# A change to a kernel

A Trainium2 kernel in raw Bass. Each change is traced through the code before it is run; then its result is given, and at the end why.

## The inputs

From the reference program:

~~~python
D_MODEL = 2048
BATCH = 1
SEQ = 512
DEPTH = 2
DEC_BATCH = 8
DEC_SEQ = 16
PAST_LEN = 128
CHUNK = 64
N_A_LAYERS = DEPTH // 2
N_B_LAYERS = DEPTH - N_A_LAYERS
MIX_WIDTH = (3 * D_MODEL) // 4
MEM_WIDTH = D_MODEL // 4
MEM_HEADS = 4
MEM_HEAD_DIM = MEM_WIDTH // MEM_HEADS
N_MEM = 256
SSM_GROUP = 16
SSM_GROUPS = MIX_WIDTH // SSM_GROUP
SSM_STATE = 64
SB_HEAD_DIM = 128
SB_HEADS = MIX_WIDTH // SB_HEAD_DIM
SB_BLOCK = 128
IN_WIDTH = 2 * MIX_WIDTH + 2 * MEM_WIDTH
OUT_WIDTH = MIX_WIDTH + MEM_WIDTH
EPS = 1e-6
DT_MIN = 1e-3
DT_MAX = 1e-1
kernel_name = 'yoco_s5_stickbreaking_stream_step'
~~~

The reference program's inputs, by name, type and shape:

~~~text
x_prompt: float32 [1, 512, 2048]
x_sample: float32 [8, 16, 2048]
cache_k: float32 [8, 128, 12, 128]
cache_v: float32 [8, 128, 12, 128]
cache_mem_k: float32 [2, 8, 256, 4, 128]
cache_mem_v: float32 [2, 8, 256, 4, 128]
state_ssm: float32 [1, 8, 96, 64, 2]
mem_prompt: float32 [1, 256, 2048]
w_in_a: float32 [1, 2048, 4096]
w_out_a: float32 [1, 2048, 2048]
g_pre_a: float32 [1, 2048]
g_post_a: float32 [1, 2048]
ssm_lam_re: float32 [1, 96, 64]
ssm_lam_im: float32 [1, 96, 64]
ssm_log_dt: float32 [1, 96]
ssm_b_re: float32 [1, 96, 64, 16]
ssm_b_im: float32 [1, 96, 64, 16]
ssm_c_re: float32 [1, 96, 16, 64]
ssm_c_im: float32 [1, 96, 16, 64]
ssm_d: float32 [1, 96, 16]
w_glu: float32 [1, 1536, 1536]
b_glu: float32 [1, 1536]
g_kv: float32 [2048]
w_kv: float32 [2048, 3072]
w_in_b: float32 [1, 2048, 4096]
w_out_b: float32 [1, 2048, 2048]
g_pre_b: float32 [1, 2048]
g_post_b: float32 [1, 2048]
w_mem_k: float32 [2, 2048, 512]
w_mem_v: float32 [2, 2048, 512]
~~~

## The kernel

This version passes the check below. Parts that the changes do not touch are left out, as marked.

~~~python
from contextlib import ExitStack
import math
import concourse.bass as bass
from concourse import mybir
F32 = mybir.dt.float32
F32R = mybir.dt.float32r
I32 = mybir.dt.int32
ALU = mybir.AluOpType
ACT = mybir.ActivationFunctionType
AX = mybir.AxisListType
ds = bass.ds
P = 128
D = 2048
KT = D // P
SEQ, NB, DSEQ = 512, 8, 16
NT = SEQ // P + 1
TOK = NT * P
HALF = TOK // 2
MIX, MEMW = 1536, 512
MIXB = MIX // P
NBLK = (2 * MIX + 2 * MEMW) // P
MH, NM = 4, 256
# ... lines 23 to 25 left out
G, ST, GH = 96, 64, 16
PAIRS = G // 2
STEPS = 8
NC = TOK // STEPS
PC = SEQ // STEPS
JB = 8
BATCHES = PAIRS // JB
# ... lines 33 to 46 left out
        self.eng, self.sem, self.n, self.start = eng, sem, 0, None
# ... lines 48 to 62 left out
def build(nc, io, out, scr):
    with ExitStack() as ctx:
        def sb(name, shape, dt=F32):
            return ctx.enter_context(nc.sbuf_tensor(name, shape, dt))
        def sem(name):
            return ctx.enter_context(nc.semaphore(name))
# ... lines 69 to 74 left out
        ident, tri, ones = sb("ident", [P, P]), sb("tri", [P, P]), sb("ones", [P, P])
# ... lines 76 to 78 left out
        FN = 22688
        FA = sb("FA", [P, FN])
        PS = ctx.enter_context(nc.psum_tensor("PS", [P, 8, 512], F32))
        def place(shapes, at=0):
            views = []
            for shape in shapes:
                n = int(math.prod(shape))
                v = FA[:, at:at + n]
                names = "abcde"[:len(shape)]
                if len(shape) > 1:
                    v = v.rearrange("p (" + " ".join(names) + ") -> p " + " ".join(names),
                                    **{names[k]: shape[k] for k in range(len(shape))})
                views.append(v)
                at += n
            assert at <= FN, at
            return views
# ... lines 95 to 99 left out
        at = 0
# ... lines 101 to 124 left out
        def split_high(eng, ph, U, k):
            slot = k % RING
            eng.wait_ge(s_ld[slot], (U - slot) * (16 // RING) + 16)
            if ph.gcol is None:
                n = ph.kts * ph.cw
                eng.activation(WH[:, slot, 0:n], RAW[:, slot, 0:n], ACT.Copy).then_inc(s_wh, 1)
# ... lines 131 to 176 left out
        s_zero = sem("zeros_set")
        s_trig, s_sin, s_pw = sem("angles_ready"), sem("sines_ready"), sem("powers_ready")
        s_pwp = sem("powers_complete")
        ROW, JUNK, ROW_ = place([(2, D), (D,), (2, D)])
        OUTROW, GB, JUNK2, ss4, RES_, RES4, DIAGS = place([(NT, D), (D,), (RW,), (2, NT, 4), (D,), (D,), (2, P)], at=2 * D)
        XROW5, = place([(D,)], at=FN - D)
        MEMROWS = [ROW[:, 0], ROW[:, 1]]
# ... lines 184 to 190 stand in the diff
            if t < NT - 1:
                return io["x_prompt"][0, P * t:P * t + P, :]
            return io["x_sample"].rearrange("b i d -> (b i) d")
        VROW = JUNK[:, 0:P]
        PRM = TMP[:, 0:384].rearrange("p (a m) -> p a m", a=3)
        PRL, DRW, PRD = TMP[:, 384:386], TMP[:, 400:416], TMP[:, 512:640]
        CPF = CP.rearrange("p a b c d -> p (a b c d)")
        WV = BVT
        KST = BVT[:, :].rearrange("p (x j c) -> p x j c", x=4, j=JB)
        YS = W[:, :, :, :].rearrange("p r j c -> p (r j) c")
# ... lines 201 to 206 left out
        s_V, s_Ve = sem("v_products"), sem("v_copied")
        s_kd, s_kde, s_kst, s_tz = sem("lags_product"), sem("lags_copied"), sem("lags_stored"), sem("tz_loaded")
        s_hp, s_fs, s_fT, s_fTe, s_fst = sem("states_ready"), sem("finals_ready"), sem("finals_turned"), sem("finals_copied"), sem("finals_stored")
        s_y, s_ye, s_yst = sem("y_products"), sem("y_ready"), sem("y_stored")
        def prime_ssm(pool):
            for k, (s, n) in enumerate(((s_ye, 3), (s_y, 3), (s_wvT, 1), (s_kd, 1), (s_cp, 1), (s_hp, 1), (s_cT, 1),
# ... lines 213 to 289 left out
        def complex_product(eng, mine, dst, a, b, t, ready=None):
# ... lines 291 to 299 left out
            if ready is not None:
                tt(dst[1], dst[1], t, ALU.add).then_inc(ready, 1)
# ... lines 302 to 322 left out
        def ssm_pool(pool, i):
            pool.wait_ge(s_cT, i + 1)
            pool.wait_ge(s_memset, 1)
            for q in range(2):
                for j, name in enumerate(("ssm_c_re", "ssm_c_im")):
                    src = io[name][0].rearrange("(x j q) h p -> x q j h p", q=2, j=JB)[ds(i, 1), q].rearrange("o j h p -> (o j) h p")
                    pool.dma_start(CR[:, j, q * ST:q * ST + ST], src).then_inc(s_crd, 16)
# ... lines 330 to 335 left out
        def ssm_products(dve, mine, i):
# ... lines 337 to 346 left out
            def output_products():
# ... lines 348 to 362 left out
                dve.tensor_tensor(CP[:, 1], CP[:, 1], t, ALU.subtract).then_inc(s_cp, 1)
                dve.wait_ge(s_cp, i + 2)
            return input_products, output_products
        def ssm_pe(pe, ph, i):
            def turn_c():
                pe.wait_ge(s_crd, i * 80 + 80)
                pe.wait_ge(s_ye, i * 3 + 3)
                for k in range(2):
                    pe.transpose(PS[:, 4, k * P:k * P + P], CR[:, k, :], ident[:])
                for k in range(2):
                    ins = pe.transpose(PS[:, 4, 256 + 64 * k:320 + 64 * k],
                                       SR[0:64, :].rearrange("b (m r) -> b r m", r=2)[:, k, :], ident[0:64, 0:64])
                ins.then_inc(s_cT, 1)
            def turn_bv():
# ... lines 377 to 379 left out
                for x in range(4):
                    for j in range(4):
                        r, jj = x // 2, 4 * (x % 2) + j
                        ins = pe.transpose(PS[:, 4 + x, j * P:j * P + P], BV[:, r, jj].rearrange("p s h -> p (s h)"), ident[:])
                ins.then_inc(s_wvT, 1)
            def products_v(part):
# ... lines 386 to 411 stand in the diff
                pe.wait_ge(s_kde, i + 2)
                for g in range(2 * JB):
                    o = PS[:, 4 + g // 6, (g % 6) * NC:(g % 6 + 1) * NC]
                    pe.matmul(o, TZ[:, g, :], U[:, g, :], start=(g % 6 == 0), stop=False, skip_group_check=True)
                pe.wait_ge(s_hp, i + 2)
                for j in range(JB):
                    o = PS[:, 4 + j // 3, (j % 3) * 2 * NC:(j % 3 + 1) * 2 * NC].rearrange("p (q c) -> p q c", q=2)
                    for r in range(2):
                        ins = pe.matmul(o, CP[:, r, j, 1:9].rearrange("p k h -> p (k h)"), HPZ[:, r, :, j, :],
                                        start=False, stop=(r == 1), skip_group_check=True)
# ... lines 422 to 424 left out
                for r in range(2):
                    ins = pe.transpose(PS[0:72, 7, r * P:r * P + P], FS[:, r].rearrange("p b j -> p (b j)"), ident[:])
# ... lines 427 to 435 left out
        def ssm_act(act, mine, i):
            def early():
# ... lines 438 to 441 left out
                act.activation(CTH[:, P:2 * P], PS[:, 4, P:2 * P], ACT.Copy, scale=-1.0)
                act.activation(CTH[:, 2 * P:384], PS[:, 4, 2 * P:384], ACT.Copy).then_inc(s_cTe, 1)
            def second():
                act.wait_ge(s_zero, 3)
                act.wait_ge(s_bv, i + 2)
                act.wait_ge(s_kd, i + 1)
                for q in range(2):
                    r = slice(q * ST, q * ST + ST)
                    ins = act.activation(BB[r, :, :, q, :], BV[r, :, :, STEPS - 1, :], ACT.Copy)
# ... lines 451 to 454 left out
                src = scr["in_a"][ds(i * 2, 2)].rearrange("m (g h) (s c) -> s h (m g) c", h=GH, s=STEPS)
                for s in range(STEPS):
                    act.dma_start(U[s * GH:s * GH + GH, :, :], src[s]).then_inc(s_u, 16)
            def copy_wv():
                act.wait_ge(s_wvT, i + 2)
                for x in range(4):
                    act.activation(WV[:, x * 512:(x + 1) * 512], PS[:, 4 + x, :], ACT.Copy).then_inc(s_wve, 1)
            def copy_v():
                for part in range(2):
# ... lines 464 to 480 stand in the diff
                act.wait_ge(s_y, i * 3 + 3)
                src = scr["lags"].rearrange("(x g) h m -> x h g m", g=2 * JB)[ds(i, 1)].rearrange("o h g m -> (o h) g m")
                for s in range(STEPS):
                    act.dma_start(TZ[s * GH:s * GH + GH, :, s * GH:P], src[:, :, 0:P - s * GH]).then_inc(s_tz, 16)
            def late():
                act.wait_ge(s_fT, i + 2)
                act.wait_ge(s_fst, i * 32 + 32)
                act.activation(FO[0:72, :].rearrange("b (m r) -> b r m", r=2),
                               PS[0:72, 7, 0:2 * P].rearrange("b (r m) -> b r m", r=2), ACT.Copy).then_inc(s_fTe, 1)
                act.wait_ge(s_fTe, i + 2)
                dst = out["ssm_sample"][0].rearrange("b (x j q) p r -> x b j (q p r)", q=2, j=JB)[ds(i, 1)].rearrange("o b j f -> (o b) j f")
                act.dma_start(dst, FO[0:64, :]).then_inc(s_fst, 16)
                dst = out["ssm_prompt"][0, 0].rearrange("(x j q) p r -> x j (q p r)", q=2, j=JB)[ds(i, 1)].rearrange("o j f -> (o j) f")
                act.dma_start(dst, FO[64:72, :]).then_inc(s_fst, 16)
                act.wait_ge(s_ye, i * 3 + 6)
                dst = scr["y"].rearrange("(x g) h (t c) -> x t h g c", g=2 * JB, t=STEPS)[ds(i, 1)].rearrange("o t h g c -> (o t) h g c")
                for t in range(STEPS):
                    act.dma_start(dst[t], YS[t * GH:t * GH + GH, :, :]).then_inc(s_yst, 16)
            return [early, second, copy_wv, copy_v, lags, spread_lags, None, None, late]
        def ssm_dve(dve, mine, i):
# ... lines 501 to 527 left out
            def first():
                dve.wait_ge(s_Ve, i * 2 + 2)
# ... lines 530 to 537 left out
            def fourth():
# ... lines 539 to 557 left out
                dve.wait_ge(s_zero, 3)
# ... lines 559 to 572 left out
                dve.tensor_tensor(YS, U[:], DTS[:].unsqueeze(2).broadcast_to([P, 2 * JB, NC]), ALU.mult).then_inc(s_fs, 1)
                dve.wait_ge(s_fs, i + 1)
            def late():
                for x, n in ((0, 6), (1, 6), (2, 4)):
                    dve.wait_ge(s_y, i * 3 + 4 + x)
                    o = YS[:, 6 * x:6 * x + n, :]
                    tt(o, o, PS[:, 4 + x, 0:n * NC].rearrange("p (g c) -> p g c", c=NC), ALU.add).then_inc(s_ye, 1)
# ... lines 580 to 585 left out
        MQ, AM = place([(MH, TOK), (MIXB, TOK)], at=FN - KT * TOK)
# ... lines 587 to 712 left out
        def mem_act(act, l, unit):
# ... lines 714 to 723 left out
            for kind, t in [(k, t) for q, k, t in MEM_STEPS if q // 4 == unit]:
                if (kind, t) in TURN:
                    layer_wait(act, l, "turned", TURN[kind, t] + 1)
                if kind == "K":
                    if t == 0:
                        layer_wait(act, 0, "q_ordered", 1)
                    act.activation(KTM(t)[:, :, 0:P], tile_of_banks(6), ACT.Copy).then_inc(mm["high_copied"], 1)
                elif kind == "P":
# ... lines 732 to 735 left out
                    if t < NT - 1:
                        act.activation(MPT[:, 0, :, :], tile_of_banks(6), ACT.Copy).then_inc(mm["high_copied"], 1)
# ... lines 738 to 748 left out
                elif kind == "O":
                    layer_wait(act, l, "value_stream", NB)
                    act.activation(OV, PS[:, 6, :], ACT.Copy).then_inc(mm["stream_copied"], 1)
        def mem_dve(dve, mine, l, unit):
# ... lines 753 to 762 left out
            def gated(t):
                if t == 0:
                    layer_wait(dve, l, "gate_ready", MH)
                for h in range(0, MH, 2 if l == 0 else MH):
                    dst, o = MQ[:, :, P * t:P * t + P], tile_of_banks(6)
                    if l == 0:
                        hh = slice(h, h + 2)
                        dst, o = (v[:, hh].rearrange("p h (c s) -> p h c s", s=STEPS) for v in (dst, o))
# ... lines 771 to 775 left out
            for kind, t in [(k, t) for q, k, t in MEM_STEPS if q // 4 == unit]:
# ... lines 777 to 807 left out
                elif kind == "O":
                    layer_wait(dve, l, "stream_turned", 1)
                    o = PS[:, 7, :].rearrange("p (m h c) -> p h m c", m=4, h=MH)
                    for h in range(MH):
                        dst, g, oh = MQ[:, h, SEQ:TOK], MS[:, h, SEQ:TOK], o[:, h]
                        if l == 0:
                            dst = dst.rearrange("p (m c s) -> p m c s", m=4, s=STEPS)
                            oh = oh.rearrange("p m (c s) -> p m c s", s=STEPS)
                            g = MS[:, h].rearrange("p (s c) -> p c s", s=STEPS)[:, 64:80, :].rearrange("p (m c) s -> p m c s", m=4)
                        else:
                            dst, g = (v.rearrange("p (m c) -> p m c", m=4) for v in (dst, g))
                        ins = dve.tensor_tensor(dst, oh, g, ALU.mult)
                    ins.then_inc(mm["gated"], 1)
        def mem_pool(pool, l, then):
            pool.memset(QZ[:], 0.0).then_inc(mm["zeros"], 1)
            for n, (kind, b, slot) in enumerate(ROWS):
                if n == 1:
                    pool.dma_start(QRAW if l == 0 else MQ[:], scr[SRC[l]][2 * MIXB:2 * MIXB + MH].rearrange("k p n -> p k n")).then_inc(mm["q_loaded"], 16)
                    pool.dma_start(MS[:], scr[SRC[l]][2 * MIXB + MH:NBLK].rearrange("k p n -> p k n")).then_inc(mm["g_loaded"], 16)
# ... lines 827 to 850 left out
        s_am, s_gb_ld = [sem(f"branch_loaded{k}") for k in range(3)], sem("gate_block_loaded")
        SG, GT, GS = place([(2, TOK), (2, TOK), (2, TOK)])
        GB1, = place([(TOK,)], at=FN - KT * TOK - TOK)
        F_Y, F_A, F_B = 0, MIXB, MIXB + KT
        ORDER_A = list(range(MIXB, KT)) + list(range(MIXB))
        GATE_BLOCKS = [0, 1, 8, 9, 10, 11]
        ORDER_B = [0, 1, 2, 3, 4, 5, 8, 9, 10, 11, 6, 7, 12, 13, 14, 15]
        def branch(k):
            return AM[:, k, :] if k < MIXB else MQ[:, k - MIXB, :]
        def fill_views(first, k):
            xh, xl, e = XH[:, k, :], XL[:, k, :], branch(k)
            if first == F_A and k < MIXB:
                xh, xl, e = natural(xh), natural(xl), by_step(e)
            return xh, xl, e
        def fill_high(act, first, k):
            xh, xl, e = fill_views(first, k)
            act.activation(xh, e, ACT.Copy).then_inc(s_fh, 1)
# ... lines 868 to 870 left out
            dve.tensor_tensor(xl, e, xh.bitcast(F32), ALU.subtract).then_inc(s_fl, 1)
        s_osq = [sem(f"out_squared{l}") for l in range(2)]
        s_osum, s_x1, s_x1st = sem("out_summed"), sem("residual_ready"), sem("x1_stored")
# ... lines 874 to 895 stand in the diff
                pe.wait_ge(s_qt, h + 2)
                pe.matmul(PS[:, 4, :], KTB[:, 0, :], QT[:, 0:SEQ], start=True, stop=False, skip_group_check=True)
                pe.matmul(PS[:, 5, 0:3 * P], KTB[:, 1, :], QT[:, P:SEQ], start=True, stop=False, skip_group_check=True)
                pe.matmul(PS[:, 5, 3 * P:], KTB[:, 4, :], QT[:, SEQ:TOK], start=False, stop=False, skip_group_check=True)
                pe.matmul(PS[:, 6, 0:2 * P], KTB[:, 2, :], QT[:, 2 * P:SEQ], start=True, stop=False, skip_group_check=True)
                pe.matmul(PS[:, 6, 2 * P:3 * P], KTB[:, 3, :], QT[:, 3 * P:SEQ], start=False, stop=False, skip_group_check=True)
                for b in range(NB):
                    ins = pe.matmul(PS[:, 6, 3 * P + DSEQ * b:3 * P + DSEQ * (b + 1)], KTB[:, 5 + b, :],
                                    QT[:, SEQ + DSEQ * b:SEQ + DSEQ * (b + 1)], start=False, stop=False, skip_group_check=True)
                ins.then_inc(s_z, 1)
            def exponents():
# ... lines 907 to 909 left out
                kw = dict(start=False, stop=False, skip_group_check=True)
                pe.matmul(PS[:, 4, P:], ones[:], SUM0[:], **kw)
                pe.matmul(PS[:, 5, P:3 * P], ones[:], SUM1[:], **kw)
                pe.matmul(PS[:, 6, P:2 * P], ones[:], SP_[:, 2, 2 * P:3 * P], **kw)
                pe.matmul(PS[:, 6, 3 * P:], ones[:], SP_[:, 1, 3 * P:], **kw)
                for x in range(3):
                    ins = pe.matmul(PS[:, 4 + x, :], tri[:], SP_[:, x, :], start=False, stop=True, skip_group_check=True)
                    ins.then_inc(s_e, 1)
            def values():
                pe.wait_ge(s_wm, h + 1)
                pe.wait_ge(s_w, h * 3 + 3)
                pe.wait_ge(s_vr, h * 48 + 48)
                kw = dict(skip_group_check=True)
                pe.matmul(PS[:, 7, :], VR[:, 0, :], WT[:, 0, :], start=True, stop=False, **kw)
# ... lines 924 to 934 stand in the diff
            count = pool.snap(pool.to_reg(count))
            pool.wait_ge(s_memset, 1)
            pool.wait_ge(s, count)
        def sb_pool(pool, mine, i):
            for r in range(2):
                h = i * 2 + r
                loop_wait(pool, s_kt, h * 4 + 4)
                for name, dst, s in (("k", KR, s_kr), ("v", VR, s_vr)):
                    if name == "v":
                        loop_wait(pool, s_o, h * 2 + 2)
                    hd = (slice(None), slice(None), ds(h, 1))
                    a = out[f"{name}_prompt"][0].rearrange("(t p) h d -> h p t d", p=P)[ds(h, 1)].rearrange("o p t d -> (o p) t d")
                    pool.dma_start(dst[:, 0:4, :], a).then_inc(s, 16)
                    a = out[f"{name}_sample"].rearrange("b i h d -> h (b i) d")[ds(h, 1)].rearrange("o p d -> (o p) d")
                    pool.dma_start(dst[:, 4, :], a).then_inc(s, 16)
                    a = io[f"cache_{name}"].rearrange("b p h d -> h p b d")[ds(h, 1)].rearrange("o p b d -> (o p) b d")
                    pool.dma_start(dst[:, 5:13, :], a).then_inc(s, 16)
                for src, ready, done in ((SP_, s_sp, s_spm), (WT, s_w, s_wm)):
# ... lines 953 to 958 left out
                    v = src[:, NEW[0], NEW[1]:NEW[1] + P].rearrange("p (b i) -> p b i", b=NB)
                    pool.affine_select(out=v, in_=v, compare_op=ALU.is_ge, fill=0.0, base=0,
                                       pattern=[[-DSEQ, NB], [0, DSEQ]], channel_multiplier=1).then_inc(done, 1)
        def sb_act(act, i, r):
            h = i * 2 + r
            def turn():
                for m in range(2):
                    act.wait_ge(s_st["in_b"][m], i * 32 + 16)
                act.wait_ge(s_qt, h + 1)
                act.dma_start(QR[:], scr["in_b"][ds(h, 1)].rearrange("o p n -> (o p) n")).then_inc(s_q, 16)
                act.wait_ge(s_z, h + 1)
                for x in range(4):
# ... lines 971 to 976 stand in the diff
                act.wait_ge(s_z, h + 2)
                act.activation(TP[:], PS[:, 4:7, :], ACT.Abs).then_inc(s_ab, 1)
                act.wait_ge(s_ab, h * 2 + 1)
                act.activation(TP[:], TP[:], ACT.Exp, scale=-1.0).then_inc(s_ab, 1)
                act.wait_ge(s_ab, h * 2 + 2)
# ... lines 982 to 998 stand in the diff
            h = i * 2 + r
            def softplus():
                dve.wait_ge(s_t, h + 1)
                for x in range(3):
                    dve.scalar_tensor_tensor(out=SP_[:, x, :], in0=PS[:, 4 + x, :], scalar=0.0, in1=TP[:, x, :],
                                             op0=ALU.max, op1=ALU.add).then_inc(s_sp, 1)
                dve.wait_ge(s_spm, h + 1)
                mine(dve.tensor_copy(SUM1[:, 0:P], SP_[:, 2, 0:P]))
                mine(dve.tensor_tensor(SUM1[:, P:], SP_[:, 2, P:2 * P], SP_[:, 2, 2 * P:3 * P], ALU.add))
                mine(dve.tensor_copy(SUM0[:, 0:P], SP_[:, 1, 0:P]))
                mine.wait()
                dve.tensor_tensor(SUM0[:, P:], SP_[:, 1, P:3 * P], SUM1[:], ALU.add).then_inc(s_sum, 1)
# ... lines 1011 to 1014 left out
        def _(sp):
            def src_wide(w, k, kts, c0, cw):
                return w.rearrange("(k p) n -> p k n", p=P)[:, k * kts:(k + 1) * kts, c0:c0 + cw] if isinstance(c0, int) \
                    else w.rearrange("(k p) n -> p k n", p=P)[:, k * kts:(k + 1) * kts, ds(c0, cw)]
# ... lines 1019 to 1046 left out
        def unit_stationary(pe, ph, U, k, n, between=None):
# ... lines 1048 to 1065 left out
        def unit_moving(pe, ph, U, k, n, tiles, fill=None, bank=0, sets=1, ready=None):
# ... lines 1067 to 1128 left out
        def group_high(act, x, r, kg):
            act.wait_ge(s_xt, x + 1)
            act.activation(turned_view(XH, r, kg), bank_view(r, x), ACT.Copy).then_inc(s_xh, 1)
# ... lines 1132 to 1141 left out
        def stage_out(act, ph, n, q, banks, stage, width, bank):
            bank_full(act, ph, n, q, banks)
            act.activation(stage, PS[:, bank + q, 0:width], ACT.Copy).then_inc(s_ev[ph.name], 1)
# ... lines 1145 to 1156 left out
        def _(pe):
# ... lines 1158 to 1165 left out
            for U in range(4 * ph.upc):
# ... lines 1167 to 1172 left out
                if U == 2:
                    pe.wait_ge(s_vecd, 64)
                    pe.wait_ge(s_xl, 8)
                    pe.transpose(PS[:, 7, 0:60], VROW[0:60, :], ident[0:60, 0:60])
                    pe.wait_ge(s_par, 64)
                    pe.wait_ge(s_parE, 1)
                    for j, (src, m) in enumerate(((PRM[0:48, 0, :], 48), (PRM[0:48, 1, :], 48), (PRM[0:48, 2, :], 48), (PRD[0:G, :], G))):
                        ins = pe.transpose(PS[:, 7, 64 + 48 * j:64 + 48 * j + m], src, ident[0:m, 0:m])
# ... lines 1181 to 1192 left out
            chunk(ph, 0)
            with pe.Fori(0, BATCHES) as i:
                ssm_pe(pe, ph, i)
            def chunks_with_memory(ph, l):
# ... lines 1197 to 1202 stand in the diff
            chunks_with_memory(ph, 0)
            pe.wait_ge(s_ev["in_a"], 64)
            ph = phases["glu"]
            pe.wait_ge(s_fl, F_Y + MIXB)
# ... lines 1207 to 1252 left out
            with pe.Fori(0, BATCHES) as i:
                first, second = sb_pe(pe, i, 0), sb_pe(pe, i, 1)
                plan = {0: [first[0]], 1: [first[1]], 3: [first[2]], 4: [first[3], second[0]], 5: [second[1]], 7: [second[2]]}
                for x in range(8):
                    for f in plan.get(x, ()):
                        f()
# ... lines 1259 to 1265 stand in the diff
            last_chunk(phases["out_b"])
        @block.scalar
        def _(act):
            mine = Order(act, s_act)
            def store_memory(n, t):
# ... lines 1271 to 1274 left out
                dst = out["mem_k_prompt" if n % 2 == 0 else "mem_v_prompt"][n // 2, 0].rearrange("m h d -> m (h d)")
                act.dma_start(dst[P * t:P * t + P, :], EST[:, t, 0:RW]).then_inc(s_st["mem"][t], 16)
# ... lines 1277 to 1284 left out
            for U in range(ph.first, ph.first + 4 * ph.upc):
# ... lines 1286 to 1288 left out
                if U == 3:
                    act.wait_ge(s_parT, 1)
                    act.activation(vec[:, 0:60], PS[:, 7, 0:60], ACT.Copy).then_inc(s_vec, 1)
# ... lines 1292 to 1311 left out
            def store_blocks(name, n, col, q):
# ... lines 1313 to 1318 left out
                act.activation(EST[:, m, h * HALF:h * HALF + HALF], PS[:, q, 0:HALF], ACT.Copy).then_inc(s_ev[name], 1)
                if h == 1:
                    act.wait_ge(s_ev[name], n * 4 + q + 1)
                    dst = scr[name][ds(col * 2 + m, 1)].rearrange("o p n -> (o p) n") if not isinstance(col, int) \
                        else scr[name][col * 2 + m]
                    act.dma_start(dst, EST[:, m, :]).then_inc(s_st[name][m], 16)
# ... lines 1325 to 1341 left out
            for n in range(13, 16):
                for k in range(ph.upc):
# ... lines 1344 to 1349 left out
                    else:
                        act.wait_ge(s_am[n - 13], 16)
                        for kb in range(4 * (n - 13), 4 * (n - 13) + 4):
                            act.activation(AM[:, kb, :], AM[:, kb, :], ACT.Gelu_apprx_tanh).then_inc(s_gel, 1)
# ... lines 1354 to 1428 left out
            def kv_chunk(n, name, col):
                for k in range(ph.upc):
                    ahead(split_high, act, ph, ph.upc * n + ph.first + k, k)
                for t in range(NT):
# ... lines 1433 to 1435 left out
                    act.activation(KV_STAGE[:, t, :], PS[:, t, :], ACT.Copy).then_inc(s_ev["kv"], 1)
                for t in range(NT):
                    act.wait_ge(s_ev["kv"], n * NT + t + 1)
                    dst = out[f"{name}_prompt"][0].rearrange("l h d -> l (h d)")[P * t:P * t + P] if t < NT - 1 else \
                        out[f"{name}_sample"].rearrange("b i h d -> (b i) (h d)")
                    act.dma_start(dst[:, ds(col, RW)], KV_STAGE[:, t, :]).then_inc(s_kvst[t], 16)
# ... lines 1442 to 1448 left out
            with act.Fori(0, BATCHES) as i:
# ... lines 1450 to 1453 left out
                chunk("in_b", i * 2 + 1, i + 1, [first[0], first[1], None, first[2]])
                chunk("in_b", i * 2 + 2, i + 10, [between, second[1], None, second[2]])
                second[3]()
# ... lines 1457 to 1462 stand in the diff
                for k in range(ph.upc):
                    U = ph.upc * n + ph.first + k
                    ahead(split_high, act, ph, U, k)
# ... lines 1466 to 1482 left out
                for q in range(4):
                    m, h = q // 2, slice(q % 2 * HALF, q % 2 * HALF + HALF)
# ... lines 1485 to 1490 left out
            act.wait_ge(s_wu, phases["out_b"].first)
# ... lines 1492 to 1497 left out
        def _(dve):
# ... lines 1499 to 1551 left out
            for n in range(ph.chunks):
# ... lines 1553 to 1560 left out
                for m in range(2):
# ... lines 1562 to 1568 left out
                    dve.tensor_tensor(AM[:, kb, :], AM[:, kb, :], SG[:, m, :], ALU.mult).then_inc(s_gm, 1)
# ... lines 1570 to 1597 left out
            def diagonal(t):
# ... lines 1599 to 1601 left out
                dve.tensor_scalar(DIAGS[:, t % 2, :], ident[:], rstd[:, 10 + t:11 + t], None, ALU.mult).then_inc(s_dg, 1)
# ... lines 1603 to 1633 left out
            with dve.Fori(0, BATCHES) as i:
# ... lines 1635 to 1637 left out
                mine.leave(BATCHES)
            for n in range(13, 16):
                for k in range(ph.upc):
# ... lines 1641 to 1643 left out
                    if k < 3:
                        mem_dve(dve, mine, 1, (n - 13) * 3 + k)
                        if n == 13 and k == 1:
                            mem_gates_dve(dve, 1)
# ... lines 1648 to 1654 stand in the diff
                            dve.tensor_tensor(AM[:, kb, :], AM[:, kb, :], GB1[:], ALU.mult).then_inc(s_gd, 1)
                            dve.wait_ge(s_gd1, j + 1)
                            dve.wait_ge(s_gd, j + 1)
                            dve.tensor_tensor(AM[:, kb, :], AM[:, kb, :], GB1[:], ALU.mult).then_inc(s_gd2, 1)
# ... lines 1659 to 1661 left out
                for q in range(4):
                    m, h, kb = q // 2, slice(q % 2 * HALF, q % 2 * HALF + HALF), 2 * (n - 12) + q // 2
# ... lines 1664 to 1666 left out
                    dve.tensor_tensor(AM[:, kb, h], AM[:, kb, h], EST[:, m, h], ALU.mult).then_inc(s_gq, 1)
            for x in range(10, KT):
# ... lines 1669 to 1674 left out
        def _(pool):
            mine = Order(pool, s_pool)
            mine(pool.memset(ident[:], 0.0))
# ... lines 1678 to 1681 left out
            mine(pool.affine_select(out=ident[:], in_=ident[:], compare_op=ALU.not_equal, fill=1.0, base=0,
# ... lines 1683 to 1689 left out
                pool.dma_start(VROW[a:b, :], v.rearrange("(k p) -> k p", p=P)).then_inc(s_vecd, 16)
            for j, name in enumerate(("ssm_lam_re", "ssm_lam_im")):
                pool.dma_start(PRM[0:48, j, :], io[name][0].rearrange("(j q) p -> j (q p)", q=2)).then_inc(s_par, 16)
            pool.dma_start(PRL[0:48, :], io["ssm_log_dt"][0].rearrange("(j q) -> j q", q=2)).then_inc(s_par, 16)
# ... lines 1694 to 1700 stand in the diff
            inverse_rms(pool, mine, 2, s_sq, 3, s_rs)
            inverse_rms(pool, mine, 3, s_sq, 4, s_rs)
            inverse_rms(pool, mine, 4, s_sq, 5, s_rs)
            ssm_params_pool(pool, mine)
            pool.wait_ge(s_xt, 4 * (NT + 2))
            pool.memset(TZ[:], 0.0).then_inc(s_zero, 1)
            pool.memset(HPZ[:], 0.0).then_inc(s_zero, 1)
            with pool.Fori(0, BATCHES) as i:
# ... lines 1709 to 1713 left out
            def load_y():
                y = scr["y"].rearrange("(k g) h n -> k (g h) n", k=MIXB)
                for k in range(3):
                    pool.dma_start(AM[:, 4 * k:4 * k + 4, :], y[4 * k:4 * k + 4].rearrange("k p n -> p k n")).then_inc(s_am[k], 16)
# ... lines 1718 to 1721 left out
            for kb in range(MIXB):
                if kb >= 2:
                    pool.wait_ge(s_gm, kb - 1)
                pool.dma_start(GT[:, kb % 2, :], scr["in_a"][MIXB + kb]).then_inc(s_gt[kb % 2], 16)
# ... lines 1726 to 1731 left out
            def x1_root(t):
                pool.wait_ge(s_x1, t + 1)
                pool.dma_start(scr["x1"][P * t:P * t + P, :], OUTROW[:, t, :]).then_inc(s_x1st, 16)
# ... lines 1735 to 1743 left out
            out_root(0, 3)
            x1_root(3)
            out_root(0, 4)
            x1_root(4)
# ... lines 1748 to 1753 stand in the diff
                mine.leave(BATCHES)
# ... lines 1755 to 1763 stand in the diff
            for t in range(NRES):
                pool.dma_start(RES[t], scr["x1"][P * t:P * t + P, :]).then_inc(s_resd[t], 16)
            for t in range(NT):
                out_root(1, t)
                pool.wait_ge(s_x1, NT + t + 1)
                if t + NRES < NT:
                    pool.dma_start(RES[t], scr["x1"][P * (t + NRES):P * (t + NRES + 1), :]).then_inc(s_resd[t], 16)
                dst = out["y_prompt"][0, P * t:P * t + P, :] if t < NT - 1 else out["y_sample"].rearrange("b i d -> (b i) d")
                pool.dma_start(dst, OUTROW[:, t, :]).then_inc(s_yout, 16)
            pool.wait_ge(s_yout, 16 * NT)
_OUTS = [("y_prompt", (1, SEQ, D)), ("y_sample", (NB, DSEQ, D)), ("k_prompt", (1, SEQ, HEADS, P)), ("v_prompt", (1, SEQ, HEADS, P)),
         ("k_sample", (NB, DSEQ, HEADS, P)), ("v_sample", (NB, DSEQ, HEADS, P)), ("ssm_prompt", (1, 1, G, ST, 2)),
         ("ssm_sample", (1, NB, G, ST, 2)), ("mem_k_prompt", (2, 1, NM, MH, P)), ("mem_v_prompt", (2, 1, NM, MH, P))]
_SCRATCH = [("in_a", (NBLK, P, TOK)), ("in_b", (NBLK, P, TOK)), ("y", (G, GH, TOK)), ("lags", (G, GH, P)),
            ("out_a", (KT, P, TOK)), ("out_b", (KT, P, TOK)), ("x1", (TOK, D))]
def kernel(**inputs):
# ... lines 1780 to 1790 left out
    scr = {name: nc.dram_tensor(f"scratch_{name}", shape, F32, kind="Internal").ap() for name, shape in _SCRATCH}
# ... lines 1792 to 1794 left out
~~~

## The check

Each version is built for the chip and then run in the instruction-level simulator with its race detector on. The run must end, and the outputs must be finite and agree with the reference within bounds. A version can fail by a data race, a semaphore race, a deadlock, NaN or inf, wrong values, a read of memory that it has not written, or a refusal by the build. The simulator fills memory that was never written with NaN and refuses most reads of bytes that still belong to an earlier tile.

## Change 1, to the kernel above

~~~diff
--- before.py
+++ after.py
@@ -184,7 +184,7 @@
         XROWS = [ROW_[:, 0], ROW_[:, 1], XROW5, ROW[:, 0], ROW[:, 1]]
         RES = [ROW[:, 0], ROW[:, 1], RES_, RES4]
         (U, CR, SR, CTH, W, FS, FO, KDS, BVT, TZ, HPZ, PW, PB, BR, BV, TMP, CP, BB, DT, KA, DTS) = place(
-            [(2 * JB, NC), (2, P), (2 * P,), (384,), (2, JB, NC), (2, NB + 1, JB), (2 * P,), (2, P), (2 * JB * P,),
+            [(2 * JB, NC), (2, P), (2 * P,), (384,), (2, JB, NC), (2, NB + 1, JB), (2 * P,), (JB, P), (2 * JB * P,),
              (2 * JB, P), (2, 2, JB, NC), (NPW, 2, PAIRS), (NPW, 2, JB), (2, JB, GH), (2, JB, STEPS, GH),
              (JB * (STEPS + 1) * GH,), (2, JB, STEPS + 1, GH), (2, JB, 2, GH), (G,), (6, 2, JB), (2 * JB,)])
         def x_rows(t):
@@ -386,26 +386,26 @@
                 if part == 0:
                     pe.wait_ge(s_u, i * 128 + 128)
                     pe.wait_ge(s_wve, i * 4 + 4)
-                for a in range(2):
-                    for j in range(4):
-                        jj = 4 * part + j
-                        for q in range(2):
-                            c = j * NC
-                            ins = pe.matmul(PS[q * ST:q * ST + ST, 4 + 2 * a + part, c:c + NC],
-                                            WV[:, (a * JB + jj) * P + q * ST:(a * JB + jj) * P + q * ST + ST], U[:, 2 * jj + q, :],
-                                            start=(j == 0), stop=True, skip_group_check=True)
+                else:
+                    pe.wait_ge(s_Ve, i * 2 + 1)
+                for j in range(4):
+                    jj = 4 * part + j
+                    for r in range(2):
+                        c = r * 2 * NC
+                        ins = pe.matmul(PS[:, 4 + j, c:c + 2 * NC], WV[:, (r * JB + jj) * P:(r * JB + jj + 1) * P],
+                                        U[:, 2 * jj:2 * jj + 2, :].rearrange("p q c -> p (q c)"), start=(r == 0), stop=True,
+                                        skip_group_check=True)
                 ins.then_inc(s_V, 1)
             def products_lags():
                 pe.wait_ge(s_cp, i + 2)
                 pe.wait_ge(s_bb, i + 2)
                 pe.wait_ge(s_Ve, i * 2 + 2)
-                for a in range(2):
+                for j in range(JB):
+                    o = PS[0:32, 4 + j // 4, (j % 4) * P:(j % 4 + 1) * P]
                     for r in range(2):
-                        for x in range(4):
-                            j = 4 * a + x
-                            ins = pe.matmul(PS[32 * x:32 * x + 32, 4 + a, 0:P], BB[:, r, j].rearrange("p q h -> p (q h)"),
-                                            CP[:, r, j, 0:8].rearrange("p k h -> p (k h)"),
-                                            start=(r == 0), stop=(r == 1), skip_group_check=True)
+                        ins = pe.matmul(o, BB[:, r, j].rearrange("p q h -> p (q h)"),
+                                        CP[:, r, j, 0:8].rearrange("p k h -> p (k h)"),
+                                        start=(r == 0 and j % 4 == 0), stop=(r == 1), skip_group_check=True)
                 ins.then_inc(s_kd, 1)
             def products_y():
                 pe.wait_ge(s_tz, i * 128 + 128)
@@ -464,17 +464,22 @@
                     act.wait_ge(s_V, i * 2 + 1 + part)
                     if part == 0:
                         act.wait_ge(s_yst, i * 128 + 128)
-                    for a in range(2):
-                        ins = act.activation(W[:, a, 4 * part:4 * part + 4, :],
-                                             PS[:, 4 + 2 * a + part, 0:4 * NC].rearrange("p (j c) -> p j c", j=4), ACT.Copy)
+                    for j in range(4):
+                        for q in range(2):
+                            r = slice(q * ST, q * ST + ST)
+                            ins = act.activation(W[r, :, 4 * part + j, :],
+                                                 PS[r, 4 + j, 0:320].rearrange("p (r q c) -> p r q c", r=2, q=2)[:, :, q, :], ACT.Copy)
                     ins.then_inc(s_Ve, 1)
             def lags():
                 act.wait_ge(s_kd, i + 2)
                 act.wait_ge(s_kst, i * 16 + 16)
-                act.activation(KDS[:], PS[:, 4:6, 0:P], ACT.Copy).then_inc(s_kde, 1)
+                for x in range(2):
+                    ins = act.activation(KDS[0:32, 4 * x:4 * x + 4, :],
+                                         PS[0:32, 4 + x, :].rearrange("p (j m) -> p j m", j=4), ACT.Copy)
+                ins.then_inc(s_kde, 1)
                 act.wait_ge(s_kde, i + 2)
-                dst = scr["lags"].rearrange("(x a b q) h m -> x (b q h) a m", a=2, b=4, q=2)[ds(i, 1)].rearrange("o p a m -> (o p) a m")
-                act.dma_start(dst, KDS[:]).then_inc(s_kst, 16)
+                dst = scr["lags"].rearrange("(x j q) h m -> x (q h) j m", j=JB, q=2)[ds(i, 1)].rearrange("o a j m -> (o a) j m")
+                act.dma_start(dst, KDS[0:32]).then_inc(s_kst, 16)
             def spread_lags():
                 act.wait_ge(s_zero, 3)
                 act.wait_ge(s_kst, i * 16 + 32)
@@ -874,22 +879,27 @@
         s_gb = sem("g_post_loaded")
         KV_STAGE, = place([(NT, RW)])
         s_kvst = [sem(f"kv_stored{t}") for t in range(NT)]
-        KR, VR, KTB, QR, QT, TP, SP_, WT, SUM1, SUM0, OS = place(
-            [(13, P), (13, P), (13, P), (TOK,), (TOK,), (3, 512), (3, 512), (3, 512), (2 * P,), (3 * P,), (TOK,)])
+        KR, VR, KTB, QR, QT, TP, SP_, WT, SUM1, SUM0, OS, WZ, OST = place(
+            [(13, P), (13, P), (13, P), (TOK,), (TOK,), (3, 512), (3, 512), (3, 512), (2 * P,), (3 * P,), (TOK,), (2, P), (P,)])
         s_q, s_qt, s_kr, s_vr = sem("q_rows"), sem("q_scaled"), sem("k_rows"), sem("v_rows")
         s_kt, s_kte, s_z, s_t = sem("k_turned"), sem("k_copied"), sem("z_ready"), sem("softplus_tail")
         s_sp, s_spm, s_sum, s_e = sem("softplus_ready"), sem("softplus_masked"), sem("later_sums"), sem("exponent_ready")
-        s_w, s_wm, s_o, s_oe, s_ost = sem("weights_exp"), sem("weights_masked"), sem("head_product"), sem("head_copied"), sem("head_stored")
+        s_w, s_wm, s_o, s_oe, s_ost, s_oss = sem("weights_exp"), sem("weights_masked"), sem("head_product"), sem("head_copied"), sem("head_stored"), sem("head_sample_stored")
         DIAG = [(0, 0), (1, 0), (2, 0), (2, 2 * P)]
         NEW = (1, 3 * P)
+        def sample_out(k0, n):
+            v = scr["out_b"][MIXB:KT].rearrange("k p n -> (k p n)").rearrange("(x p m) -> x p m", p=P, m=P)
+            return v[ds(k0, n)].rearrange("o p m -> (o p) m") if not isinstance(k0, int) else v[k0:k0 + n]
         def sb_pe(pe, i, r):
             h = i * 2 + r
             def turn():
                 pe.wait_ge(s_kr, h * 48 + 48)
-                pe.wait_ge(s_oe, h * 2 + 2)
+                pe.wait_ge(s_oe, h * 3 + 2)
                 for x in range(4):
                     for j in range(4 * x, min(4 * x + 4, 13)):
                         ins = pe.transpose(PS[:, 4 + x, (j % 4) * P:(j % 4 + 1) * P], KR[:, j, :], ident[:])
+                    if x == 3:
+                        ins = pe.transpose(PS[:, 7, P:2 * P], OST[:], ident[:])
                     ins.then_inc(s_kt, 1)
             def scores():
                 pe.wait_ge(s_kte, h * 4 + 4)
@@ -924,11 +934,11 @@
                 pe.matmul(PS[:, 7, P:], VR[:, 1, :], WT[:, 1, 0:3 * P], start=False, stop=False, **kw)
                 pe.matmul(PS[:, 7, 2 * P:], VR[:, 2, :], WT[:, 2, 0:2 * P], start=False, stop=False, **kw)
                 pe.matmul(PS[:, 7, 3 * P:], VR[:, 3, :], WT[:, 2, 2 * P:3 * P], start=False, stop=True, **kw).then_inc(s_o, 1)
-                pe.matmul(PS[:, 4, 0:P], VR[:, 4, :], WT[:, 1, 3 * P:], start=True, stop=False, **kw)
-                for b in range(NB):
-                    c = slice(DSEQ * b, DSEQ * (b + 1))
-                    ins = pe.matmul(PS[:, 4, c], VR[:, 5 + b, :], WT[:, 2, 3 * P + DSEQ * b:3 * P + DSEQ * (b + 1)],
-                                    start=False, stop=True, **kw)
+                pe.matmul(PS[:, 4, 0:P], WT[:, 1, 3 * P:], VR[:, 4, :], start=True, stop=False, **kw)
+                for a in range(2):
+                    for m in range(4):
+                        ins = pe.matmul(PS[32 * m:32 * m + 32, 4, 0:P], WZ[:, a, 32 * m:32 * m + 32], VR[:, 5 + 2 * m + a, :],
+                                        start=False, stop=(a == 1), **kw)
                 ins.then_inc(s_o, 1)
             return turn, scores, exponents, values
         def loop_wait(pool, s, count):
@@ -971,6 +981,10 @@
                     n = min(4, 13 - 4 * x)
                     act.wait_ge(s_kt, h * 4 + 5 + x)
                     act.activation(KTB[:, 4 * x:4 * x + n, :], PS[:, 4 + x, 0:n * P].rearrange("p (j m) -> p j m", m=P), ACT.Copy).then_inc(s_kte, 1)
+                act.wait_ge(s_oss, h * 16 + 16)
+                act.activation(OS[:, SEQ:TOK], PS[:, 7, P:2 * P], ACT.Copy).then_inc(s_oe, 1)
+                act.wait_ge(s_oe, h * 3 + 3)
+                act.dma_start(sample_out(h, 1), OS[:, SEQ:TOK]).then_inc(s_oss, 16)
                 act.wait_ge(s_q, h * 16 + 16)
                 act.activation(QT[:], QR[:], ACT.Copy, scale=SCALE).then_inc(s_qt, 1)
             def softplus():
@@ -982,17 +996,23 @@
                 act.activation(TP[:], TP[:], ACT.Ln, bias=1.0).then_inc(s_t, 1)
             def exponential():
                 act.wait_ge(s_o, h * 2 + 2)
-                for x in range(3):
+                act.wait_ge(s_zero, 4)
+                for x in range(2):
                     act.wait_ge(s_e, h * 3 + 1 + x)
                     act.activation(WT[:, x, :], PS[:, 4 + x, :], ACT.Exp).then_inc(s_w, 1)
+                act.wait_ge(s_e, h * 3 + 3)
+                past = PS[:, 6, 3 * P:].rearrange("p (m a i) -> p a m i", a=2, i=DSEQ)
+                for a in range(2):
+                    act.activation(WZ[:, a, :].rearrange("p (m a i) -> p a m i", a=2, i=DSEQ)[:, a], past[:, a], ACT.Exp)
+                act.activation(WT[:, 2, 0:3 * P], PS[:, 6, 0:3 * P], ACT.Exp).then_inc(s_w, 1)
             def output():
                 act.wait_ge(s_ost, h * 16 + 16)
                 act.wait_ge(s_o, h * 2 + 3)
                 act.activation(OS[:, 0:SEQ], PS[:, 7, :], ACT.Copy).then_inc(s_oe, 1)
                 act.wait_ge(s_o, h * 2 + 4)
-                act.activation(OS[:, SEQ:TOK], PS[:, 4, 0:P], ACT.Copy).then_inc(s_oe, 1)
-                act.wait_ge(s_oe, h * 2 + 4)
-                act.dma_start(scr["out_b"][ds(h, 1)].rearrange("o p n -> (o p) n"), OS[:]).then_inc(s_ost, 16)
+                act.activation(OST[:], PS[:, 4, 0:P], ACT.Copy).then_inc(s_oe, 1)
+                act.wait_ge(s_oe, h * 3 + 4)
+                act.dma_start(scr["out_b"][ds(h, 1)].rearrange("o p n -> (o p) n")[:, 0:SEQ], OS[:, 0:SEQ]).then_inc(s_ost, 16)
             return turn, softplus, exponential, output
         s_ab = sem("magnitudes")
         def sb_dve(dve, mine, i, r):
@@ -1197,6 +1217,8 @@
                 for n in range(13, 16):
                     for k in range(ph.upc):
                         at = ((n - 13) * 3 + k) * 4
+                        if l == 1 and at == 4:
+                            pe.wait_ge(s_oe, 39)
                         unit_stationary(pe, ph, ph.upc * n + ph.first + k, k, n, (lambda q: mem_pe(pe, l, at + q)) if k < 3 else None)
             pe.wait_ge(s_ye, 21)
             pe.wait_ge(s_fTe, 7)
@@ -1259,7 +1281,8 @@
                     n = i * 2 + 1 + x // 4
                     unit_stationary(pe, ph, (i * 2 + 1 + x // 4) * 4 + ph.first + x % 4, x % 4, n)
                 second[3]()
-            pe.wait_ge(s_oe, 26)
+            pe.wait_ge(s_oe, 38)
+            pe.transpose(PS[:, 7, P:2 * P], OST[:], ident[:]).then_inc(s_kt, 1)
             chunks_with_memory(ph, 1)
             pe.wait_ge(s_ev["in_b"], 64)
             row_chunks(phases["out_b"], (F_B, ORDER_B), last=1)
@@ -1457,6 +1480,11 @@
             ph = phases["in_b"]
             def load_gate(j):
                 act.dma_start(GB1[:], scr["in_b"][MIXB + GATE_BLOCKS[j]]).then_inc(s_gb_ld, 16)
+            act.wait_ge(s_kt, 53)
+            act.wait_ge(s_oss, 208)
+            act.activation(OS[:, SEQ:TOK], PS[:, 7, P:2 * P], ACT.Copy).then_inc(s_oe, 1)
+            act.wait_ge(s_oe, 39)
+            act.dma_start(sample_out(BATCHES * 2, 1)[0], OS[:, SEQ:TOK]).then_inc(s_oss, 16)
             for m in range(2):
                 act.wait_ge(s_st["in_b"][m], 208)
             for n in range(13, 16):
@@ -1648,7 +1676,7 @@
                         j = (n - 13) * 3 + k - 2
                         if j == 0:
                             for x in range(2):
-                                dve.wait_ge(s_am[x], 32)
+                                dve.wait_ge(s_am[x], 48)
                         if 0 <= j < 6:
                             kb = GATE_BLOCKS[j]
                             dve.wait_ge(s_gb_ld, 16 * (j + 1))
@@ -1694,7 +1722,7 @@
             pool.dma_start(DRW[0:G, :], io["ssm_d"][0]).then_inc(s_par, 16)
             pool.memset(BB[:], 0.0).then_inc(s_zero, 1)
             prime_ssm(pool)
-            for k, (s, n) in enumerate(((s_oe, 2), (s_kt, 4), (s_qt, 1), (s_z, 1), (s_o, 2), (s_ost, 16))):
+            for k, (s, n) in enumerate(((s_oe, 2), (s_kt, 4), (s_qt, 1), (s_z, 1), (s_o, 2), (s_ost, 16), (s_oss, 16))):
                 pool.memset(marks[0:1, 20 + k:21 + k], 0.0).then_inc(s, n)
             inverse_rms(pool, mine, 0, s_sq, 1, s_rs)
             inverse_rms(pool, mine, 1, s_sq, 2, s_rs)
@@ -1748,6 +1776,8 @@
             pool.wait_ge(s_x1st, 80)
             for t in range(NT):
                 pool.wait_ge(s_kvst[t], 96)
+            mine(pool.memset(OST[:], 0.0))
+            pool.memset(WZ[:], 0.0).then_inc(s_zero, 1)
             with pool.Fori(0, BATCHES) as i:
                 mine.enter(i, 4)
                 sb_pool(pool, mine, i)
@@ -1755,9 +1785,11 @@
             for m in range(2):
                 pool.wait_ge(s_st["in_b"][m], 208)
             pool.wait_ge(s_ost, 16 * 13)
+            pool.wait_ge(s_oss, 16 * 14)
             def load_heads():
                 for k in range(2):
-                    pool.dma_start(AM[:, 6 * k:6 * k + 6, :], scr["out_b"][6 * k:6 * k + 6].rearrange("k p n -> p k n")).then_inc(s_am[k], 16)
+                    pool.dma_start(AM[:, 6 * k:6 * k + 6, 0:SEQ], scr["out_b"][6 * k:6 * k + 6, :, 0:SEQ].rearrange("k p n -> p k n")).then_inc(s_am[k], 16)
+                    pool.dma_start(AM[:, 6 * k:6 * k + 6, SEQ:], sample_out(6 * k + 1, 6).rearrange("k p n -> p k n")).then_inc(s_am[k], 16)
             mem_pool(pool, 1, load_heads)
             pool.wait_ge(s_fl, F_B + KT)
             pool.dma_start(GB[:], io["g_post_b"].broadcast_to([P, D])).then_inc(s_gb, 16)
~~~

### Trace

1. The hunks in order.
- `place`: `KDS` goes from `(2, P)` to `(JB, P)`, and the views behind it move.
- `products_v`: banks 4..7, 320 columns each, with a new wait on `s_Ve`.
- `products_lags`: partitions 0:32 of banks 4 and 5.
- `copy_v`, `lags`: matching reads, and a new `scr["lags"]` pattern.
- Attention `place`: adds `WZ`, `OST`; adds `s_oss`, `sample_out`.
- `turn` on PE: `s_oe` factor 3, and a transpose of `OST` into bank 7 columns 128:256.
- `values`: sample output with tokens on partitions, through `WZ`.
- ACT `turn`, `exponential`, `output`: new copies, counts and stores.
- Tails: PE `s_oe` 38 and 39, `s_kt` 53, `s_oss` 208.
- DVE: `s_am` 48. Pool: priming, memsets, `s_oss` 224, `load_heads` split.

2. Does the larger `KDS` fit? Up to `FO` the columns are 1280+256+256+384+1280+144+256 = 3856. `KDS` is 3856..4880, `BVT` ..6928, `TZ` ..8976, `HPZ` ..11536. The rest is 6480 plus 112*NPW. NPW is in left-out lines. The limit 22688 needs NPW up to 41; staying below `XROW5` at 20640 needs NPW up to 23. `ROW_` covers 6144..10240, and the views used early (`PW`, `TMP`, `BB`, `CP`) all lie above 11536. `TZ` and `HPZ` are memset only after `s_xt` reaches `4 * (NT + 2)`. No overlap shows.

3. `products_v`, NC=80. For j=0, part 0: `jj`=0, r=0 writes bank 4 columns 0:160, r=1 columns 160:320. `start=(r == 0)` clears the bank's bits, and r=1 then finds clear bits and overwrites. The stationary is all 128 columns (q, state); the moving operand holds both q groups. The wanted blocks are rows of q with columns of q. `copy_v` views 320 as (r q c), takes `[:, :, q, :]` on rows `q*64..`, shape [64, 2, 80], equal to `W[r, :, 4*part+j, :]`. Values agree.

4. Part 1 reuses the same banks. Does something free them? `pe.wait_ge(s_Ve, i * 2 + 1)`: `s_Ve` rises once per part and `first` on DVE waits `i*2+2`, so it is unprimed. At i=0 the wait is 1, at i=3 it is 7, at i=5 it is 11, each reached by part 0's last activation. Beside `s_yst`, which counts the y stores of the trip before, ACT's part 0 needs only `s_V` 2i+1, which PE has given. Whether PE's left-out slot order puts a unit that ACT needs between these cannot be seen; the printed lines show no cycle.

5. `products_lags`: j=0, r=0 starts bank 4, quadrant 0. j=1, r=0 has start False in columns 128:256, where bits are clear, so it overwrites; r=1 adds. j=4 starts bank 5. This is the disjoint-column idiom that the Trainium skill's PSUM page allows. The preceding `s_Ve` wait of 2i+2 frees the banks. `products_y` starts all 128 partitions afresh.

6. `lags`: `KDS[0:32, 4x:4x+4, :]` is [32,4,128], as is the source. DRAM `(x j q) h m -> x (q h) j m` gives 6 blocks of [32,8,128]; q and h are contiguous neighbours. Old j was 4a+b, so the content is unchanged. Completion stays 16 on `s_kst`.

7. Attention space: 4992+1280+4608+256+384+640 = 12160. `WZ` is 12160..12416 and `OST` 12416..12544. `GB1` is 11808..12448 and `MQ` starts at 12448, so both new views alias later buffers. The earlier occupant is `OUTROW` rows 3 and 4. Its stores end by `s_x1st` 80, and its PE readers must end before the KV products counted by `s_kvst` 96; pool waits on both before the memsets.

8. Are the later aliases safe? `mem_pool(pool, 1, ...)` loads `MQ` after `s_oss` 224. That last store follows `s_oe` 39, which follows the `OST` transpose, so `OST` is dead. `load_gate` calls are in left-out lines; if they come after memory work fed by pool, they are ordered after the last `OS` store. No printed line decides that.

9. `s_oe`: primed 2, three per head. Head h: turn copy 3h+3, `OS` 3h+4, `OST` 3h+5. PE turn waits 3h+2: 2, 5, ..., 35. After head 11 it is 38, then 39. ACT's waits 3h+3 and 3h+4 match their copies. `s_kt`: 4+48 = 52, then 53. `s_oss`: 16+192 = 208, then 224 = 16*14. `s_am`: 16+32 = 48. All counts close.

10. Bank 7: PE's x=3 step writes columns 0:128 and 128:256, ACT copies both after 4h+8. `scores` touches only banks 4..6. `values` overwrites bank 7 only after `s_w` 3h+3, which follows that copy on ACT. At the tail the copy runs beside memory unit 0; steps fed by pool come after `s_oss` 224, and later units wait for `s_oe` 39.

11. `OST` rewrite in `output(h)`: PE's reader in turn h finished before ACT passed `s_kt` 4h+8. `WZ` rewrite: `act.wait_ge(s_o, h * 2 + 2)` covers the previous head's products. `OS[:, SEQ:TOK]` is guarded by `s_oss` 16h+16.

12. Sample arithmetic: batch b=2m+a has columns 32m+16a of `WZ[:, a]`; the other 16 columns of each 32 stay zero from the memset, awaited by `s_zero` 4 (three before plus one). First product [token, d] with start clears bank 4, then each m adds onto its quadrant. Operands start at partitions 0/32/64/96 on the output, which is legal. The masks touch `NEW` = (1, 3P) and `DIAG`, never (2, 3P:), so past weights need none; `WT[:, 2, 3P:]` has no remaining reader.

13. DRAM: `out_b[12:16]` holds 20 blocks of 128x128. Blocks 0..12 are used, block h holding head h-1. `load_heads` reads 1..6 and 7..12, written in natural [d, token] form. Block 0 is zeros and unread.

14. First read of `OST`: `mine(pool.memset(OST[:], 0.0))`, then PE at head 0 after `s_kr` 48. Does anything order them? PE's wait is on DMAs issued later from pool. Issue does not by itself mean the memset has completed, and ACT's own code waits on `s_oe` before its stores. Whether `mine.enter(i, 4)` waits for `s_pool` is in left-out lines. A wait there closes it; without one this pair is a possible race. The transposed block is junk either way, since block 0 is never read.

15. `marks[0:1, 26:27]` is new; the width of `marks` is left out.

16. Weighing: arithmetic, layouts and every printed count agree. The riskiest new access is PE's first read of `OST`, separated from the memset by pool's loop entry and the `s_kr` loads; the line expected to close it is `mine.enter(i, 4)` together with `pe.wait_ge(s_kr, h * 48 + 48)`. A race there ranks first among the possible failures, a hidden slot-order hang second. The forecast is a pass.

Verdict before the run: it passes the check (chance of passing: 68 in 100).

### Result

The version failed with a data race.

~~~text
RaceCondition: Single-core race (core 0)
READ(FA) without proper synchronization with prior op WRITE(FA) which is Pool instruction #221, but this READ is only synchronized with Pool instructions through #220.
Prior Instruction I-11627 :  PL Memset wait:S[kv_stored4]>=96 out=[dt.float32@FA_set+12416:[[22688, 128], [1, 128]]] mode=Const constant=0  update:S[gpsimd_steps]++1
Current Instruction I-5034 :  PE Matmult out=[dt.float32@PS_set+3712:[[4096, 128], [1, 128]]] in=[dt.float32@ident_set:[[128, 128], [1, 128]], dt.float32@FA_set+12416:[[22688, 128], [1, 128]]] start_tensor_calc=True stop_tensor_calc=True is_transpose=True tile_size=(128, 128) tile_position=(0, 0)  update:S[k_turned]++1
~~~

## Trying a fix

Step 14 found this: PE I-5034 reads `OST` (`FA` column 12416) ordered only through Pool #220, while memset #221 signals just `gpsimd_steps`. The memset must signal PE. `s_zero`, also carrying `WZ`, can count it, making both attention waits 5.

~~~diff
--- before.py
+++ after.py
@@ -896,4 +896,5 @@
                 pe.wait_ge(s_kr, h * 48 + 48)
                 pe.wait_ge(s_oe, h * 3 + 2)
+                pe.wait_ge(s_zero, 5)
                 for x in range(4):
                     for j in range(4 * x, min(4 * x + 4, 13)):
@@ -997,5 +998,5 @@
             def exponential():
                 act.wait_ge(s_o, h * 2 + 2)
-                act.wait_ge(s_zero, 4)
+                act.wait_ge(s_zero, 5)
                 for x in range(2):
                     act.wait_ge(s_e, h * 3 + 1 + x)
@@ -1777,5 +1778,5 @@
             for t in range(NT):
                 pool.wait_ge(s_kvst[t], 96)
-            mine(pool.memset(OST[:], 0.0))
+            pool.memset(OST[:], 0.0).then_inc(s_zero, 1)
             pool.memset(WZ[:], 0.0).then_inc(s_zero, 1)
             with pool.Fori(0, BATCHES) as i:
~~~

`s_zero` gets three increments before attention and two now, so 5 means that both `OST` and `WZ` are set. PE waits for it before its first `OST` transpose, and neither memset waits on PE's attention work, so no cycle arises. Earlier waits for 3 precede the new increments. The remaining risk is a second fault hidden by the early stop, such as an alias in left-out lines or the tail around bank 7. Chance of passing: 80 in 100.

The patched version passed the check.

The run confirms that the patched version meets the check's bounds and that the reported pair is now ordered; it was not run on a chip. The patch cures the fault. Its count of 5 also holds PE's K transposes and first `OST` read behind the `WZ` memset, slightly more order than that read needs. Pool could instead wait for its `OST` memset before issuing the head's loads.

## Why change 1 failed

Completion of a Pool instruction gates whatever waits on that instruction's semaphore and does not hold back the next Pool instruction, as the Trainium skill's page "GPSIMD Engine Reference" states. A DMA issued later from the same queue does not stand in for it. Before the change PE's `turn` read only `KR` and `ident`, and `s_kr` counts the very DMAs that fill `KR`.

If the read does come early on a chip, its value goes to block 0 of `sample_out`, while `load_heads` reads blocks 1 to 12. A late memset cannot overwrite head 0's `OST` result either: ACT's `s_zero` 4 counts the later `WZ` memset, and each Q7 core takes the memsets in order. Harm to the printed outputs is therefore not expected; not run.

The trace in hindsight. Step 14 asked the right question about the right pair, then left it open, and step 16 credited it to `mine.enter(i, 4)` together with `pe.wait_ge(s_kr, h * 48 + 48)`. The second cannot close it alone: step 14 itself had said that issue is not completion. The first was expected to help though no printed line showed such a wait. The next printed line gave the contrast: `pool.memset(WZ[:], 0.0).then_inc(s_zero, 1)` is awaited by `act.wait_ge(s_zero, 4)` before ACT writes `WZ`, and PE's reads of `WZ` follow ACT through `s_w`. No printed line leads from the `OST` memset's completion to PE's first read. An access with no closing line should have outweighed the counts that agreed.

Step 14's remark on ACT waiting for `s_oe` before its stores orders nothing for PE's read. Step 11 checked later rewrites of `OST` but not the memset against ACT's first write; `s_zero` 4 closes that in the failing version, and 5 does in the patched version. The recounted columns and semaphore totals in steps 2, 7 and 9 hold.

To carry over. When a change adds an initial memset for a buffer that another engine reads on the first trip of a loop, find the chain of waits that leads from the memset's completion to the read, for example directly on its semaphore or through another engine that waited for it. A wait on a DMA issued later from the memset's queue does not replace it, unless that queue waited for the memset, or made an explicit drain, before issuing the DMA; this holds even when the first value is discarded.
